# A change to a kernel

A Trainium2 kernel in Tile. Each change is traced through the code before it is run; then its result is given, and at the end why.

## The inputs

From the reference program:

~~~python
D_MODEL = 1024
BATCH = 1
SEQ = 512
DEPTH = 2
CHUNK = 64
Q_BLOCK = 128
A_WIDTH = D_MODEL // 2
CONV_WIDTH = 31
B_WIDTH = D_MODEL // 2
LRU_BLOCKS = 8
LRU_BLOCK_DIM = B_WIDTH // LRU_BLOCKS
LRU_CONV_WIDTH = 4
LRU_C = 8.0
IN_WIDTH = 2 * A_WIDTH + 2 * B_WIDTH
DIFF_HEADS = D_MODEL // 128
DIFF_HEAD_DIM = 64
DIFF_V_DIM = 2 * DIFF_HEAD_DIM
QK_WIDTH = DIFF_HEADS * 2 * DIFF_HEAD_DIM
V_WIDTH = DIFF_HEADS * DIFF_V_DIM
ROPE_THETA = 10000.0
D_FF = ((8 * D_MODEL // 3 + 255) // 256) * 256
LN_EPS = 1e-5
DN_ALPHA = (2 * DEPTH) ** 0.25
DN_BETA = (8 * DEPTH) ** -0.25
N_EVEN = (DEPTH + 1) // 2
N_ODD = DEPTH // 2
NEG_INF = -1e30
HEAD_DIM = 64
H_SB = 4
H_FOX = 4
H_MLA = 4
H_DIL = 4
N_HEADS_OUT = H_SB + H_FOX + H_MLA + H_DIL
D_MIX = N_HEADS_OUT * HEAD_DIM
MLA_Q_LORA = 256
MLA_KV_LORA = 128
MLA_NOPE = 64
MLA_ROPE = 32
MLA_V = HEAD_DIM
DIL_BRANCHES = ((128, 1), (512, 4), (2048, 16))
N_BR = len(DIL_BRANCHES)
N_SB = 3 * H_SB * HEAD_DIM
N_GROUPS = 4
TOP_K = 2
def setup_inputs(seed=0):
    out = dict(first_inputs(seed))
    for name, value in second_inputs(seed + 1).items():
        if name != "x":
            out[name + "_2"] = value
    return out
def setup_inputs(seed=0):
    import zlib
    import numpy as np
    out = dict(_drawn_inputs(seed))
    spreads = {}
    factors = {'even_b_in': 3.58,
     'even_conv_b': 4.077,
     'even_cnorm_g': 5.371,
     'even_cnorm_b': 6.999,
     'even_lru_conv_b': 3.647,
     'even_b_a': 42.303,
     'even_b_x': 33.098,
     'odd_subln_g': 5.683,
     'b_forget_2': 8.0,
     'g_cq_2': 8.0,
     'g_ckv_2': 5.064,
     'g_head_2': 3.994,
     'b_group_2': 23.966,
     'b_expert_2': 8.0}
    for name, (base, spread) in spreads.items():
        noise = np.random.default_rng([zlib.crc32(name.encode()), seed]).standard_normal(out[name].shape)
        drawn = base * np.exp(spread * noise) if base else spread * noise
        out[name] = __import__('jax').numpy.asarray(drawn.astype(out[name].dtype))
    for name, factor in factors.items():
        out[name] = (out[name] * factor).astype(out[name].dtype)
    return out
~~~

## The kernel

This version passes the check below. Parts that the changes do not touch are left out, as marked.

~~~python
import math
from types import SimpleNamespace
from functools import partial
from itertools import cycle
from contextlib import ExitStack, contextmanager, nullcontext
import numpy as np
import concourse.bass as bass
import concourse.tile as tile
from concourse import mybir
from concourse._compat import with_exitstack
F32 = mybir.dt.float32
F32R = mybir.dt.float32r
BF16 = mybir.dt.bfloat16
I32 = mybir.dt.int32
AF = mybir.ActivationFunctionType
ALU = mybir.AluOpType
AX = mybir.AxisListType.X
PSUM = bass.MemoryType.PSUM
DRAM = bass.MemoryType.DRAM
P = 128
T = 512
NT = T // P
D = 1024
KD = D // P
DFF = 2816
ALPHA = math.sqrt(2.0)
LN_EPS = 1e-5
LAMBDA_INIT = 0.8 - 0.6 * math.exp(-0.3)
NEG = -1e30
NE = 16
DE = 512
MAXB = NE + 7
SIZES = (16, 64, P)
SUREB = 8
# ... lines 35 to 41 stand in the diff
SBWAIT = 4.0
LONG = 5.5
L0ORDER = (0, 4, 5, 1, 6, 7, 2, 3)
MIX = dict(mm=2, s=2, t=2, o=2)
DIFF = dict(mm=2, s=2, t=2, o=2)
_COLS = {}
def _cols_layout():
    n = 0
    for name, c in (
        ("b_in", 16), ("conv_w", 124), ("conv_b", 4), ("cn_g", 4), ("cn_b", 4), ("lconv_w", 16),
        ("lconv_b", 4), ("b_a", 4), ("b_x", 4), ("lam", 4), ("subln", 1), ("g_cq", 4), ("g_ckv", 2),
        ("g_head", 16), ("b_forget", 2), ("ln_g", 64), ("ln_b", 64),
    ):
        _COLS[name] = n
        n += c
    return n
NCOLS = _cols_layout()
_CF = {}
def _consts():
    parts = []
    at = 0
    def add(name, a):
        nonlocal at
        a = np.asarray(a, np.float32).reshape(P, -1)
        _CF[name] = (at, a.shape[1])
        at += a.shape[1]
        parts.append(a)
    p = np.arange(P)
    f = np.arange(P)
    add("ident", np.eye(P))
    add("negtri", -(p[:, None] >= f[None, :]).astype(np.float32))
    add("sbmask", (p[:, None] < f[None, :]))
    pos = np.arange(T, dtype=np.float32)
    inv = np.float32(10000.0) ** (-np.arange(32, dtype=np.float32) / np.float32(32))
    ang = (pos[:, None] * inv[None, :].astype(np.float32)).astype(np.float32)
    cos, sin = np.cos(ang), np.sin(ang)
    add("cos", cos.T[p % 32])
    add("sin", sin.T[p % 32] * np.where(p % 64 < 32, -1.0, 1.0)[:, None])
    inv = np.float32(10000.0) ** (-np.arange(16, dtype=np.float32) / np.float32(16))
    ang = (pos[:, None] * inv[None, :].astype(np.float32)).astype(np.float32)
    add("cosm", np.cos(ang).reshape(NT, P, 16).transpose(1, 0, 2))
    add("sinm", np.sin(ang).reshape(NT, P, 16).transpose(1, 0, 2))
    add("iota", np.tile(f[None, :], (P, 1)))
    add("iota_p", p[:, None])
    add("hval", np.tile((np.arange(8) % 4)[None, :], (P, 1)))
    add("firstw", np.tile(np.array([4, 3, 2, 1])[None, :], (P, 1)))
    add("some", np.tile(128.0 * np.arange(4)[None, :] + 0.5, (P, 1)))
    add("full", np.tile(128.0 * np.arange(1, 4)[None, :] - 0.5, (P, 1)))
    neg = np.float32(NEG)
    c0 = _CF["iota"]
    at_masks = at
    q, k = p[:, None], f[None, :]
    add("m_causal", np.where(k <= q, 0, neg))
    add("m_strict_t", np.where(q < k, 0, neg))
    add("m_band", np.where(k >= q, 0, neg))
    add("m_mod4", np.where((k <= q) & ((q - k) % 4 == 0), 0, neg))
    add("m_chunk", np.where(q // 64 >= k // 64, 0, neg))
    add("m_all", np.full((P, P), neg))
    sel = np.zeros((P, 4, P), np.float32)
    for h in range(4):
        for r in range(3):
            sel[32 * r + h, h, :] = 1.0
    add("sel", sel)
    _CF["masks"] = (at_masks, at - at_masks)
    return np.concatenate(parts, axis=1)
CONSTS = _consts()
class _Net:
    def __init__(self, ctx, tc, a, out):
        self.ctx, self.tc, self.nc, self.a, self.out = ctx, tc, tc.nc, a, out
        nc = self.nc
        pool = lambda name, bufs=1, **kw: ctx.enter_context(tc.tile_pool(name=name, bufs=bufs, **kw))
        self.const = pool("const")
        self.keep = pool("keep")
        self.ring = pool("ring")
# ... lines 116 to 123 left out
        self.raws, self.parts = [], []
# ... lines 125 to 144 left out
    def load_masks(self):
# ... lines 146 to 148 left out
        with self.tc.tile_pool(name="init", bufs=1) as pool:
            raw = pool.tile([P, nm // 5], F32, name="rawc")
            for h in range(5):
                cs = slice(h * nm // 5, (h + 1) * nm // 5)
# ... lines 153 to 164 left out
    def uid(self, s):
        self.n += 1
        return f"{s}_{self.n}"
    def banks(self, **bufs):
        free = iter(range(8))
        self.bank = {tag: cycle([next(free) for _ in range(n)]) for tag, n in bufs.items()}
    def ps(self, tag):
        return self.psum.tile([P, T], F32, tag=f"bank{next(self.bank[tag])}", name=self.uid(tag))
    def sm(self, shape, dtype=F32, tag=None, bufs=None):
        tag = tag or "sm" + "x".join(map(str, shape)) + str(dtype)[-4:]
        return self.small.tile(shape, dtype, tag=tag, name=self.uid("sm"), bufs=bufs)
    def split(self, hi, lo, x, eng=None):
        ins = self.nc.scalar.activation(hi, x, AF.Copy)
        self.last_lo = (eng or self.nc.vector).tensor_sub(lo, x, hi)
        return ins
# ... lines 180 to 183 left out
    def ring_tiles(self, pool, raws, parts):
        self.raws = self.raws + [pool.tile([P, 2048], F32, name=self.uid("raw")) for _ in range(raws)]
        self.parts = self.parts + [tuple(pool.tile([P, 2048], F32R, name=self.uid("wpart")) for _ in range(2))
                                   for _ in range(parts)]
        self.at = [0, 0]
    @contextmanager
    def ring_order(self, order, pool=None):
        parts = self.parts
        more = [tuple(pool.tile([P, 2048], F32R, name=self.uid("wmore")) for _ in range(2))] if pool else []
        self.parts, self.at[1] = [(parts + more)[n] for n in order], 0
        yield
        self.parts, self.at[1] = parts, 0
    def after_norm(self, wait=True):
        return self.tc.issue_after(self.ln_end.ins) if wait and self.ln_end else nullcontext()
    def weights(self, ap, kk, meanwhile=None, wait=False, pieces=1):
        n = ap.shape[-1]
        raw = self.next_raw()
        hi, lo = self.parts[self.at[1] % len(self.parts)]
        self.at[1] += 1
        pieces = 4 if meanwhile else pieces
        for i in range(pieces):
            cs = slice(i * n // pieces, (i + 1) * n // pieces)
# ... lines 206 to 208 left out
            with self.after_norm(wait):
                self.split(hi[:, cs], lo[:, cs], raw[:, cs])
# ... lines 211 to 213 left out
        mm = self.nc.tensor.matmul
        mm(out, lhsT=ls[0], rhs=rs[0], start=start, stop=False)
        mm(out, lhsT=ls[0], rhs=rs[1], start=False, stop=False)
        mm(out, lhsT=ls[1], rhs=rs[0], start=False, stop=stop)
    def stationary(self, w, xT, cols, ps=None, toks=slice(0, T)):
        ps = self.ps("mm") if ps is None else ps
# ... lines 220 to 223 left out
    def stationary_group(self, items, xT, between=(), tags=("mm",) * 4):
        out = [self.ps(t) for _, t in zip(items, tags)]
        for toks in [slice(0, 256), slice(256, T)] if between else [slice(0, T)]:
# ... lines 227 to 231 left out
    def first_group(self, items, xT, rows):
        turn0, turn1, gain = self.late_ln(rows, on_pool=True)
# ... lines 234 to 237 left out
    def project(self, hT, chunks, kts, scale, tile_major):
        nc = self.nc
        for half in range(2):
            cs = slice(half * T, half * T + T)
# ... lines 242 to 250 left out
                    ps[i] = self.ps("mm")
# ... lines 252 to 262 left out
            x, ps = self.xs[i][:, half * T:half * T + T], self.ps("mm")
# ... lines 264 to 270 left out
                x, ps, n = self.xs[i][:, half * T:half * T + T], self.ps("mm"), chunks[half][1]
# ... lines 272 to 275 left out
    def ln_rows(self, li, t):
        self.nc.sync.dma_start(t, self.a["rows"][li:li + 1].to_broadcast([P, 2, D]))
# ... lines 278 to 295 left out
    def ln_norm(self, i, eps):
        *_, (rs, nm) = self.ln_scale(i, eps)
        self.nc.scalar.activation(self.xs[i], self.xs[i], AF.Identity, bias=nm, scale=rs)
    def ln_turned(self, i, li, bufs, bank="s"):
        nc = self.nc
        xT = self.xT
        for h in range(2):
# ... lines 303 to 306 left out
            for f in range(4):
                n, fs = 4 * h + f, slice(f * P, (f + 1) * P)
# ... lines 309 to 314 left out
            self.last_act = self.split(o[0], o[1], bufs[h].rearrange("p (f t) -> p f t", f=4))
# ... lines 316 to 322 left out
    def route_norm(self, l, li, steps):
        nc = self.nc
        mm = nc.tensor.matmul
        gb = self.ln_rows(li, self.raws[1].rearrange("p (a d) -> p a d", a=2))
        turned, stats = {}, {}
        def turn(i, h):
            ps, buf = self.ps("s"), self.grab()
            for f in range(4):
                fs = slice((4 * h + f) * P, (4 * h + f + 1) * P)
# ... lines 332 to 337 left out
        def logits(i):
# ... lines 339 to 342 left out
            self.drop(turned[i, 0], turned[i, 1])
# ... lines 344 to 354 left out
        for i in range(NT):
# ... lines 356 to 366 left out
            *_, stats[i] = self.ln_scale(i, LN_EPS)
# ... lines 368 to 385 left out
    def last_ln(self, add, g, b, eps):
        nc, pool = self.nc, self.nc.gpsimd
        def gain(eng, i, h, ops=(0, 1)):
            x, cs = self.x_halves(i)[h], slice(h * T, h * T + T)
# ... lines 390 to 416 left out
    def load_xT(self, g):
        x = self.xs[g]
        self.nc.sync.dma_start(x, self.a["xT"][:, 2 * g * T:(2 * g + 2) * T])
        for h in range(2):
            self.split(self.xT[0][:, 2 * g + h], self.xT[1][:, 2 * g + h], x[:, h * T:(h + 1) * T])
# ... lines 422 to 424 left out
    def ffn(self, l, li):
        nc, tc, a, xT = self.nc, self.tc, self.a, self.xT
        with tc.tile_pool(name=f"ffn{l}", bufs=1) as pool, self.ring_order(((0, 1, 2, 3), (2, 3, 0, 1))[l], pool):
            rows = pool.tile([P, 2, D], F32, name=self.uid("rows"))
            zeros = pool.tile([P, T], F32, name=self.uid("zeros"))
# ... lines 430 to 434 left out
            for g, n in enumerate(FG):
                hT = [pool.tile([P, n, T], F32R, tag=f"h{i}", name=self.uid("h")) for i in range(2)]
                m = 0
                while m < n:
# ... lines 439 to 441 left out
                    for j in range(step):
                        w = self.weights(a["gu"][l, m0 + m + j], KD, wait=not first, pieces=1 + first)
                        items += [(w, slice(0, P)), (w, slice(P, 2 * P))]
                    ps = self.first_group(items, xT, rows) if first else self.stationary_group(items, xT)
                    for j in range(step):
                        s = pool.tile([P, T], F32, tag="silu", name=self.uid("silu"), bufs=2)
                        nc.scalar.activation(s, ps[2 * j], AF.Silu)
                        nc.vector.tensor_mul(s, s, ps[2 * j + 1])
                        self.split(hT[0][:, m + j], hT[1][:, m + j], s)
# ... lines 451 to 462 left out
                if last:
                    self.finish_ln(gen, li, [rows[:, n // 2, n % 2 * T:n % 2 * T + T] for n in range(4)])
                else:
                    for _ in gen:
                        pass
                m0 += n
    def conv_lru(self, li):
        nc, tc, a, xT = self.nc, self.tc, self.a, self.xT
        with tc.tile_pool(name="l0", bufs=1) as pool:
# ... lines 472 to 474 left out
            for n, c in enumerate(L0ORDER):
# ... lines 476 to 479 left out
                ps = self.stationary_group([(w, slice(0, P)), (w, slice(P, 2 * P))], xT)
                if c < 4:
                    if taps:
                        taps.pop()()
# ... lines 484 to 492 left out
            taps.pop(0)()
            self.load_x()
            yT = self.xT
            for j in range(4):
                self.split(yT[0][:, 4 + j], yT[1][:, 4 + j], r.ge[j])
# ... lines 498 to 503 left out
    def conv_input(self, pool, j, pv, pg):
        nc = self.nc
        sg = pool.tile([P, T], F32, tag="sg", name=self.uid("sg"), bufs=2)
        nc.scalar.activation(sg, pg, AF.Sigmoid, bias=self.col("b_in", 4 + j))
        pad = pool.tile([P, T + 30], F32, tag="pad", name=self.uid("pad"), bufs=2)
# ... lines 509 to 511 left out
    def conv(self, pool, cv, j, pad):
        nc = self.nc
        w = lambda k: self.col("conv_w", j * 31 + k)
        ps = self.ps("to"[j % 2])
        n = T + PTAPS - 1
        pads = [pool.tile([P, T + 30], F32R, tag=f"pad{i}", name=self.uid("pad"))[:, :n] for i in range(2)]
        self.split(*pads, pad[:, :n])
        ws = [pool.tile([P, PTAPS], F32R, tag=f"taps{i}", name=self.uid("taps")) for i in range(2)]
        self.split(*ws, self.cols[:, _COLS["conv_w"] + j * 31:_COLS["conv_w"] + j * 31 + PTAPS])
        for k in range(PTAPS):
            d = [pool.tile([P, P], F32R, tag=f"diag{i}", name=self.uid("diag"), bufs=DIAGS) for i in range(2)]
# ... lines 523 to 530 left out
    def decay(self, pool):
        nc = self.nc
        lam = self.cols[:, _COLS["lam"]:_COLS["lam"] + 4]
        t = lambda: pool.tile([P, 4], F32, name=self.uid("dk"))
# ... lines 535 to 550 left out
    def lru_conv(self, pool, r, j, pr, pg):
        nc = self.nc
        pad = pool.tile([P, T + 3], F32, tag="bpad", name=self.uid("bpad"), bufs=2)
        nc.vector.memset(pad[:, :3], 0.0)
        nc.scalar.activation(pad[:, 3:], pr, AF.Identity, bias=self.col("b_in", 12 + j))
        nc.scalar.activation(r.ge[j], pg, AF.Gelu_apprx_tanh, bias=self.col("b_in", 8 + j))
        xc = r.xc[j]
        nc.vector.tensor_scalar(xc, pad[:, :T], self.col("lconv_w", j * 4), self.col("lconv_b", j),
                                op0=ALU.mult, op1=ALU.add)
        for k in range(1, 4):
            nc.vector.scalar_tensor_tensor(xc, pad[:, k:k + T], self.col("lconv_w", j * 4 + k), xc,
                                           op0=ALU.mult, op1=ALU.add)
    def lru_gates(self, pool, r, a):
        nc = self.nc
        wg = []
        for n, raw in (("w_a", r.gr[3]), ("w_x", r.gi[3])):
            hl = [pool.tile([P, T], F32R, name=f"{n}{i}") for i in range(2)]
            nc.scalar.dma_start(raw, a[n])
            self.split(*hl, raw)
            wg.append([x.rearrange("p (k n) -> p k n", k=4) for x in hl])
        for j in range(4):
            xh = [pool.tile([P, T], F32R, tag=f"xh{i}", name=self.uid("xh")) for i in range(2)]
            self.split(xh[0], xh[1], r.xc[j])
            for w, b, g in ((wg[0], "b_a", r.gr[j]), (wg[1], "b_x", r.gi[j])):
                ps = self.ps("s")
                self.mm3(ps, [h[:, j] for h in w], xh, True, True)
                nc.scalar.activation(g, ps, AF.Sigmoid, bias=self.col(b, j))
            nc.gpsimd.tensor_mul(r.gi[j], r.gi[j], r.xc[j])
    def lru(self, r, s_col):
        nc = self.nc
        for j in range(4):
            s = s_col[:, j:j + 1]
            nc.scalar.activation(r.aa[j], r.gr[j], AF.Exp, scale=s)
            nc.scalar.activation(r.gr[j], r.gr[j], AF.Tanh, scale=s)
        nc.scalar.preload_act_table_set("natural_log_exp_and_others")
        for j in range(4):
            u, th = r.xc[j], r.gr[j]
            nc.vector.tensor_mul(u, r.aa[j], r.aa[j])
            nc.vector.scalar_tensor_tensor(u, u, 1.0, th, op0=ALU.add, op1=ALU.mult)
            nc.vector.tensor_scalar(u, u, -1.0, 1e-36, op0=ALU.mult, op1=ALU.max)
            nc.scalar.activation(u, u, AF.Ln)
        for j in range(4):
            u = r.xc[j]
            nc.scalar.activation(u, u, AF.Exp, scale=0.5)
            nc.vector.tensor_mul(u, u, r.gi[j])
            nc.vector.tensor_tensor_scan(r.gr[j], r.aa[j], u, 0.0, op0=ALU.mult, op1=ALU.add)
            nc.vector.tensor_mul(r.ge[j], r.gr[j], r.ge[j])
    def conv_norm(self, pool, r, yT, meanwhile):
        nc = self.nc
        acc, rs, v, w = r.cv, r.aa[0], r.aa[1], r.aa[2]
        neg = pool.tile([P, P], F32, name="nmean")
        nc.vector.memset(neg, -1.0 / 512.0)
        pos = pool.tile([P, P], F32, name="pmean")
        nc.vector.memset(pos, 1.0 / 512.0)
        pm = self.ps("s")
        for j in range(4):
            nc.tensor.matmul(pm, lhsT=neg, rhs=acc[j], start=j == 0, stop=j == 3)
        pv = self.ps("s")
        for j in range(4):
            nc.vector.tensor_add(acc[j], acc[j], pm)
            sq = r.gr[j]
            nc.scalar.activation(sq, acc[j], AF.Square)
            nc.tensor.matmul(pv, lhsT=pos, rhs=sq, start=j == 0, stop=j == 3)
        meanwhile()
        nc.vector.tensor_scalar(v, pv, LN_EPS, None, op0=ALU.add)
        nc.scalar.activation(rs, v, AF.Ln)
        nc.scalar.activation(rs, rs, AF.Exp, scale=-0.5)
        nc.vector.tensor_mul(w, rs, rs)
        nc.vector.tensor_mul(w, w, v)
        nc.vector.tensor_scalar(w, w, -0.5, 1.5, op0=ALU.mult, op1=ALU.add)
        nc.vector.tensor_mul(rs, rs, w)
        for j in range(4):
            nc.vector.tensor_mul(acc[j], acc[j], rs)
            nc.scalar.activation(acc[j], acc[j], AF.Silu, scale=self.col("cn_g", j), bias=self.col("cn_b", j))
            self.split(yT[0][:, j], yT[1][:, j], acc[j])
    def diff_attention(self, li):
        nc, tc, a, xT = self.nc, self.tc, self.a, self.xT
# ... lines 628 to 633 stand in the diff
                              + [(a["o_out"][half, kg], 4) for kg in range(2) for half in range(2)])
            with tc.manual_schedule(engines={nc.tensor.engine}):
                qk = {}
                chunk = lambda h: h if h < 2 else h + 4
                w = [self.chunk(n) for n in range(2)]
                *turns, gain = self.late_ln(v[:, 2:])
                ps = self.stationary_group([(w[h], slice(j * P, j * P + P)) for h in range(2) for j in range(2)], xT,
                                           turns, ("mm", "mm", "t", "t"))
                for h in range(2):
                    self.done(h)
                    qk[h] = [self.rope_new(ps[2 * h + j]) for j in range(2)]
                nlam = self.diff_lambda(pool)
                gcol = pool.tile([P, 1], F32, name="gsub")
                nc.vector.tensor_scalar(gcol, self.col("subln"), 1.0 - LAMBDA_INIT, None, op0=ALU.mult)
                gain()
                self.weave(self.diff_values(v))
                heads = [self.diff_head(h, qk, v, nlam) for h in range(8)]
                steps = self.pipelined_heads(heads)
                n = 3 * 6 * NT
                self.weave(steps[:n], sum((self.diff_qk(h, h + 4, qk) for h in range(2, 8)), []))
                turned = lambda hs: sum((self.diff_turned(heads[h], h, gcol) for h in hs), [])
                out = self.out_add(xT, range(4), (12, 13), 0, ALPHA, True)
                self.weave(steps[n:], turned(range(4)) + out[:-HELD])
                self.weave(turned(range(4, 7)) + out[-HELD:] + turned([7]))
                last = lambda i: self.out_add(xT, range(4, 8), (14, 15), 0, 1.0, False, [i])
            self.finish_ln(self.tiles_of(last), li, [self.grab() for _ in range(4)])
    def diff_lambda(self, pool):
        nc = self.nc
        lv = pool.tile([P, 4, 64], F32, name="lv")
        nc.scalar.dma_start(lv.rearrange("p a b -> p (a b)"), self.a["lams"].to_broadcast([P, 256]))
        pr = pool.tile([P, 2, 64], F32, name="lp")
        nc.vector.tensor_mul(pr, lv[:, 0:4:2], lv[:, 1:4:2])
        s = pool.tile([P, 2], F32, name="ls")
        nc.vector.tensor_reduce(s, pr, axis=AX, op=ALU.add)
        nc.scalar.activation(s, s, AF.Exp)
        r = pool.tile([P, 1], F32, name="lneg")
        nc.vector.tensor_sub(r, s[:, 1:2], s[:, 0:1])
        nc.vector.tensor_scalar(r, r, -LAMBDA_INIT, None, op0=ALU.add)
        return r
    def diff_qk(self, h, chunk, qk):
        ps = {}
        def column(j, k):
            self.pump()
            if k == 0:
                ps[j] = self.ps("mm")
            self.mm3(ps[j], [t[:, k, j * P:(j + 1) * P] for t in self.chunk(chunk)], [t[:, k] for t in self.xT],
                     k == 0, k == KD - 1)
            if k == KD - 1:
                if j:
                    self.done(chunk)
                qk.setdefault(h, []).append(self.rope_new(ps[j]))
        return [(0.65, partial(column, j, k)) for j in range(2) for k in range(KD)]
    def diff_values(self, v):
        ps = {}
        def f(half, i, k):
            self.pump()
            if k == 0:
                ps[0] = self.ps("mm")
            n = 2 + 2 * half + k // 4
            self.mm3(ps[0], [t[:, k, i * P:(i + 1) * P] for t in self.xT], [t[:, k % 4] for t in self.chunk(n)],
                     k == 0, k == KD - 1)
            if i == NT - 1 and k % 4 == 3:
                self.done(n)
            if k == KD - 1:
# ... lines 698 to 706 stand in the diff
        r = SimpleNamespace()
        def scores(i):
            if i == 0:
                r.den, r.rd = self.sm([P, 2, NT]), self.sm([P, 2, NT])
            q, k = qk[h]
# ... lines 712 to 720 stand in the diff
                nc.vector.tensor_scalar(nm[:, m:m + 1], mx[:, m:m + 1], -0.125, None, op0=ALU.mult)
                pm.append(self.grab())
# ... lines 723 to 729 stand in the diff
            nc.vector.scalar_tensor_tensor(pm[0][:, :n], pm[1][:, :n], cc, pm[0][:, :n], op0=ALU.mult, op1=ALU.add)
            self.drop(pm[1])
            return pm[0], i + 1
        def values(i, at):
            if i == 0:
                r.o = self.ps("o")
            for j in range(i + 1):
                mm(r.o[:, i * P:(i + 1) * P], lhsT=at[:, j * P:(j + 1) * P], rhs=v[:, j, h * P:(h + 1) * P],
                   start=j == 0, stop=j == i)
            if i < NT - 1:
                return
            o = r.o.rearrange("p (i c) -> p i c", i=NT)
            r.out, ss, rd = self.grab(), self.sm([P, NT]), r.rd[:, 0]
            out = r.out.rearrange("p (i c) -> p i c", i=NT)
            nc.scalar.activation(out, o, AF.Square)
            nc.vector.tensor_reduce(ss, out, axis=AX, op=ALU.add)
            for _ in range(2):
                nc.vector.tensor_mul(ss, ss, rd)
            nc.vector.tensor_scalar(ss, ss, 1.0 / P, LN_EPS, op0=ALU.mult, op1=ALU.add)
            self.rsqrt(ss, NT)
            nc.vector.tensor_mul(ss, ss, rd)
            nc.vector.tensor_mul(out, o, ss.unsqueeze(2).to_broadcast([P, NT, P]))
        r.units = [(i, scores, values) for i in range(NT)]
        return r
    def pipelined_heads(self, heads):
        return self.pipelined([u for r in heads for u in r.units],
                              lambda i, s, v: (0.48 * (i + 1), 0.11 * (i + 1), 0.22 * (i + 1)),
                              lambda i, s, v: s(i), lambda i, s, v, at: v(i, at))
    def diff_turned(self, r, h, gcol):
        def f():
            pt = self.ps("t")
            for i in range(NT):
                self.nc.tensor.transpose(pt[:, i * P:(i + 1) * P], r.out[:, i * P:(i + 1) * P], self.ident)
            self.split_scaled(self.xT[0][:, h], self.xT[1][:, h], pt, gcol)
            self.drop(r.out)
        return [(0.43, f)]
    def tiles_of(self, steps):
        for i in range(NT):
            for _, f in steps(i):
                f()
            yield i,
    def split_scaled(self, hi, lo, ps, g):
        nc = self.nc
        nc.scalar.activation(hi, ps, AF.Copy, scale=g)
        nc.vector.scalar_tensor_tensor(lo, ps, g, hi, op0=ALU.mult, op1=ALU.subtract)
    def weave(self, *lists):
        at = []
        for n, steps in enumerate(lists):
            total, t = sum(s[0] for s in steps) or 1.0, 0.0
            for m, (c, f, *_) in enumerate(steps):
                at.append((t / total, n, m, f))
                t += c
        for _, _, _, f in sorted(at, key=lambda x: x[:3]):
            f()
    def fill(self, steps, others):
        t, end = 0.0, []
        def other():
            for n, (c, f, *need) in enumerate(others):
                if not need or need[0] < len(end) and t >= end[need[0]] + LONG:
                    del others[n]
                    f()
                    return c
        for c, f, need, after in steps:
            ready = 0.0 if need is None else end[need] + after
            while t < ready:
                d = other()
                if d is None:
                    break
                t += d
            t = max(t, ready)
            f()
            t += c
            end.append(t)
        for _, f, *_ in others:
            f()
    def grab(self):
        return self.free.pop(0)
    def drop(self, *bufs):
        self.free += bufs
    def chunks_start(self, chunks):
# ... lines 810 to 812 left out
        for n in range(len(self.parts)):
            self.done(n - len(self.parts))
        self.hold = False
        for _ in range(4):
# ... lines 817 to 823 left out
    def done(self, n):
        n += len(self.parts)
        if n >= len(self.chunk_aps):
            return
        def half(h):
            raw = self.chunk_raw[n]
            m = raw.shape[-1]
            cs = slice(h * m // 2, (h + 1) * m // 2)
            with self.after_norm(n >= 2):
                self.split(*[t[:, cs] for t in self.parts[n % len(self.parts)]], raw[:, cs])
            if h:
                kk = self.chunk_aps[n][1]
                self.chunk_w[n] = [t[:, :m].rearrange("p (k n) -> p k n", k=kk) for t in self.parts[n % len(self.parts)]]
                self.chunk_fetch(n + RAW)
        self.pending += [lambda: half(0), lambda: half(1)]
    def pump(self):
        if self.pending and not self.hold:
            self.pending.pop(0)()
# ... lines 842 to 845 left out
    def mixing(self, l, li):
        nc, tc, a, xT = self.nc, self.tc, self.a, self.xT
        small = self.small
        with tc.tile_pool(name=f"mix{l}", bufs=1) as pool, tc.tile_pool(name=f"mixs{l}", bufs=4) as self.small:
            self.pool = pool
            tiles = lambda n, shape: [pool.tile([P] + shape, F32, name=self.uid("mx")) for _ in range(n)]
# ... lines 852 to 863 left out
            rows = self.quads[-1].rearrange("p (a b) t -> p a (b t)", a=2)
            with tc.manual_schedule(engines={tc.nc.tensor.engine}):
                *turns, gain = self.late_ln(rows, "t")
                s1 = self.section(xT, (0, 1, 2), rope=True, classes=True, first=turns)
                self.weave(s1.steps)
                gain()
                s2 = self.section(xT, (3, 4, 5), rope=True, classes=True)
# ... lines 871 to 882 left out
                merged = self.merge_branches((n1, n2, d0))
                sba = self.stick_breaking(sb)
                n = 16
                others = mla.steps + fox.steps[:n]
                for m, (_, f) in enumerate(merged.steps):
                    others.insert(16 + 4 * m, (0.0, f))
                self.fill(sba.steps, others)
                heads = self.mla_heads(l, mla)
                self.weave(heads.steps, fox.steps[n:])
                oT = self.xT
                half = lambda t, o: lambda h: t.qk[64 * (h % 2):64 * (h % 2) + 64, o + h // 2]
                ma = self.softmax_heads(heads, lambda h: heads.qT[:96, h], lambda h: heads.kT[:96, h], 96.0 ** -0.5, None,
                                        lambda: self.quads.extend((heads.qT, heads.kT)))
                fa = self.softmax_heads(fox, half(fox, 0), half(fox, 2), 1.0, mla, lambda: self.quads.append(fox.qk))
                both = self.pipelined(ma.units + fa.units, lambda h, i, *_: (0.3 * (i + 1), 0.11 * (i + 1), 0.21 * (i + 1)),
                                      lambda h, i, s, v: s(h, i), lambda h, i, s, v, at: v(h, i, at))
                ma_end = 3 * len(ma.units) + 2
                after_ma = lambda steps: [(c, f, ma_end) for c, f in steps]
                self.fill(both, after_ma(self.heads_transposed(l, 2, ma, oT))
                          + self.heads_transposed(l, 3, merged, oT) + self.heads_transposed(l, 0, sba, oT)
                          + self.out_add(oT, (6, 7, 0, 1), (17, 18), 0, ALPHA, True)
                          + after_ma(self.out_add(oT, (4, 5), (19, 20), 0, 1.0, False, range(2))))
                self.moe_first(l, li)
                add = lambda kts, k0, i: [f for _, f in self.out_add(oT, kts, (19, 20), k0, 1.0, False, [i])]
                more = [f for i in (2, 3) for f in add((4, 5), 0, i)]
                n = len(more) // 2
                steps = [f for _, f in self.heads_transposed(l, 1, fa, oT)]
                for f in more[:n] + steps + more[n:]:
                    f()
                self.route_norm(l, li, lambda i: add((2, 3), 2, i))
        self.small = small
    def section(self, xT, ids, rope=False, classes=False, first=None):
        nc = self.nc
        r = SimpleNamespace(steps=[])
        ps = {}
        def column(j, k, toks):
            self.pump()
            if (j, k) == (0, 0) and toks.start == 0:
                r.qk = self.quads.pop(0)
            if k == 0 and toks.start == 0:
                ps[j] = self.ps("s" if first and j > 1 else "mm")
            w, o = self.chunk(ids[j // 2]), j % 2 * P
            self.mm3(ps[j][:, toks], [t[:, k, o:o + P] for t in w], [t[:, k, toks] for t in xT], k == 0, k == KD - 1)
            if k < KD - 1 or toks.stop < T:
                return
            if j % 2:
                self.done(ids[j // 2])
            if rope:
                self.rope2(ps[j], r.qk[:, j], classes)
            elif j < 2:
                nc.scalar.activation(r.qk[:, j], ps[j], AF.Copy, scale=0.125)
            else:
                nc.vector.tensor_copy(r.qk[:, j], ps[j])
        def value(i, k):
            self.pump()
            if (i, k) == (0, 0):
                r.v = self.vs.pop(0)
            if i % 2 == 0 and k == 0:
                ps["v"] = self.ps("mm")
            toks = slice(i, T, 4) if classes else slice(i * P, (i + 1) * P)
            o = i % 2 * 256
            self.mm3(ps["v"][:, o:o + 256], [t[:, k, toks] for t in xT], [t[:, k] for t in self.chunk(ids[2])],
                     k == 0, k == KD - 1)
            if k == KD - 1 and i % 2:
                nc.scalar.activation(r.v[:, i - 1:i + 1, :, 0:64],
                                     ps["v"].rearrange("p (i h d) -> p i h d", i=2, h=4), AF.Copy)
                if i == NT - 1:
                    self.done(ids[2])
        for toks in [slice(0, 256), slice(256, T)] if first else [slice(0, T)]:
            for j in range(4):
                if first and toks.start == 0 and 1 <= j <= 2:
                    r.steps.append((0.8, first[j - 1]))
                r.steps += [(0.65, partial(column, j, k, toks)) for k in range(KD)]
# ... lines 956 to 962 stand in the diff
            nc.scalar.activation(sh[o:o + 32], ps[o + 32:o + 64], AF.Copy)
            nc.vector.tensor_copy(sh[o + 32:o + 64], ps[o:o + 32])
# ... lines 965 to 970 stand in the diff
        nc.vector.tensor_add(out, *u)
        self.drop(sh, t)
    def exp_rows(self, s, nm, scale, n):
        nc = self.nc
        r = s.rearrange("p (n c) -> p n c", n=n)
        mx = self.sm([P, n])
        nc.vector.tensor_reduce(mx, r, axis=AX, op=ALU.max)
        nc.vector.tensor_scalar(nm, mx, -scale, None, op0=ALU.mult)
        w = s.shape[-1]
        p = self.grab()
        for j in range(n):
            cs = slice(j * (w // n), (j + 1) * (w // n))
            nc.scalar.activation(p[:, cs], s[:, cs], AF.Exp, bias=nm[:, j:j + 1], scale=scale)
        return p
    def transposed(self, p, n):
        nc = self.nc
        pt = self.ps("t")
        for c in range(n):
            nc.tensor.transpose(pt[:, c * P:(c + 1) * P], p[:, c * P:(c + 1) * P], self.ident)
        at = self.grab()
        nc.scalar.activation(at[:, :n * P], pt[:, :n * P], AF.Copy)
        self.drop(p)
        return at
    def pipelined(self, units, cost, scores, values):
        p, at, steps, place = {}, {}, [], {}
        def s(n):
            p[n] = scores(*units[n])
        def t(n):
            at[n] = self.transposed(*p.pop(n))
        def v(n):
            b = at.pop(n)
            values(*units[n], b)
            self.drop(b)
        kinds = (s, None, 0.0), (t, s, 2.4), (v, t, 1.0)
        for n in range(len(units) + 2):
            for k, (f, before, after) in enumerate(kinds):
                m = n - k
                if 0 <= m < len(units):
                    place[f, m] = len(steps)
                    steps.append((cost(*units[m])[k], partial(f, m), place.get((before, m)), after))
        return steps
    def dilated(self, br, sec):
        nc = self.nc
        mm = nc.tensor.matmul
        r = SimpleNamespace()
        o = {}
        def begin(h):
            if not hasattr(r, "out"):
                r.out = self.outs.pop(0)
                r.nd = r.out.rearrange("p (i h c) -> p i h c", i=NT, h=4)
                r.ns = self.sm([P, 4, NT], tag="dnm", bufs=2)
            rows = slice(64 * (h % 2), 64 * (h % 2) + 64)
            return sec.qk[rows, h // 2], sec.qk[rows, 2 + h // 2]
        def end(h):
            nc.scalar.activation(r.nd[:, :, h, 0:65], o[h][:, :260].rearrange("p (i c) -> p i c", i=NT), AF.Copy)
            if h == 3:
                nc.vector.tensor_copy(r.nd[:, :, :, 65], r.ns.rearrange("p h i -> p i h"))
                self.vs.append(sec.v)
        def scores(h):
            q, k = begin(h)
            s = self.ps("s")
            for i in range(NT):
                cs = slice(i * P, (i + 1) * P)
                mm(s[:, cs], lhsT=q[:, cs], rhs=k[:, cs], start=True, stop=False)
                mm(s[:, cs], lhsT=self.identb, rhs=self.mask("m_causal" if br == 1 else "m_mod4"), start=False, stop=True)
            if h == 3:
                self.quads.append(sec.qk)
            return self.exp_rows(s, r.ns[:, h], 0.125, NT), NT
        def values(h, at):
            o[h] = self.ps("o")
            for i in range(NT):
                mm(o[h][:, i * 65:i * 65 + 65], lhsT=at[:, i * P:(i + 1) * P], rhs=sec.v[:, i, h], start=True, stop=True)
            end(h)
        def scores2(h, i2):
# ... lines 1045 to 1075 left out
    def natural(self, d):
        nc = self.nc
        buf = self.dram.tile([T, 264], F32, name=self.uid("perm"))
        nc.gpsimd.dma_start(buf.rearrange("(j r) c -> j (r c)", r=4), d.out)
        r = SimpleNamespace(out=self.outs.pop(0))
# ... lines 1081 to 1120 left out
    def heads_tile(self, r, out=None):
        r.out = self.outs.pop(0) if out is None else out
        r.o4 = r.out[:, :1024].rearrange("p (i h c) -> p i h c", i=NT, h=4)
    def head_norm(self, o, den, out):
        nc = self.nc
        buf, ss = self.grab(), self.sm([P, NT])
# ... lines 1127 to 1129 left out
        self.drop(buf)
        r = self.sm([P, NT])
        if den is not None:
            nc.vector.reciprocal(r, den)
            for _ in range(2):
# ... lines 1135 to 1153 left out
        ps = {}
# ... lines 1155 to 1157 left out
                ps[0] = self.ps("mm")
# ... lines 1159 to 1166 left out
    def mla_project(self, l, xT, ids):
        nc = self.nc
        r = SimpleNamespace(steps=[], mt=[])
        ps = {}
        def column(i, k):
# ... lines 1172 to 1175 left out
                ps[i] = self.ps("mm")
            w = self.chunk(ids[k // 4])
            self.mm3(ps[i][:, :420], [t[:, k, i * P:(i + 1) * P] for t in xT], [t[:, k % 4] for t in w], k == 0, k == 7)
            if k == 7:
                m, junk = self.grab(), self.grab()
# ... lines 1181 to 1183 left out
                self.drop(junk)
# ... lines 1185 to 1204 left out
    def mla_heads(self, l, mla):
# ... lines 1206 to 1208 left out
        def normed(f):
            if f == 0:
                r.cT, r.u = ([self.grab() for _ in range(3)] for _ in range(2))
# ... lines 1212 to 1219 left out
        def forget():
            self.forget_row(l, mla)
            self.drop(*mla.mt)
            r.qT, r.kT, r.v = self.quads.pop(0), self.quads.pop(0), self.vs.pop(0)
        def project(i):
            cs = slice(i * P, (i + 1) * P)
# ... lines 1226 to 1229 left out
            qkt[i] = q, k = self.grab(), self.grab()
# ... lines 1231 to 1237 left out
        def turned(i):
            for b, dst in zip(qkt[i], (r.qT, r.kT)):
# ... lines 1240 to 1243 left out
                self.drop(b)
            if i == NT - 1:
                self.drop(*r.cT, *r.u)
# ... lines 1247 to 1253 left out
    def rope_rows(self, eng, i, out, x):
        n = x.shape[1]
        cm, sn = (self.c(k)[:, 16 * i:16 * i + 16].unsqueeze(1).to_broadcast([P, n, 16]) for k in ("cosm", "sinm"))
        t = [self.sm([P, n, 16]) for _ in range(4)]
# ... lines 1258 to 1264 left out
    def forget_row(self, l, mla):
# ... lines 1266 to 1269 left out
        bufs = [self.grab() for _ in range(3)]
# ... lines 1271 to 1280 left out
        mla.crow = cp = self.pool.tile([96, T], BF16, tag="cp", name=self.uid("cp"))
# ... lines 1282 to 1287 left out
        self.drop(*bufs)
    def softmax_heads(self, sec, q, k, scale, row, end):
        nc = self.nc
        mm = nc.tensor.matmul
# ... lines 1292 to 1318 left out
    def stick_breaking(self, sec):
        nc = self.nc
        mm = nc.tensor.matmul
# ... lines 1322 to 1324 left out
        def scores(u):
            h, j = units[u]
            rows = slice(64 * (h % 2), 64 * (h % 2) + 64)
            q, k = sec.qk[rows, h // 2], sec.qk[rows, 2 + h // 2]
# ... lines 1329 to 1331 left out
            e = sp[h, j] = self.grab()
# ... lines 1333 to 1338 left out
            if 0 < j < NT - 1:
                a = later[h, j] = self.grab()
# ... lines 1341 to 1344 left out
        def sums(u):
            h, j = units[u]
            n = T - j * P
            s = ss.pop(u)
# ... lines 1349 to 1353 left out
            wt[h, j] = self.grab()
            nc.scalar.activation(wt[h, j][:, :n], s[:, :n], AF.Exp)
            if j < NT - 1:
                self.drop(sp.pop((h, j)), later.pop((h, j + 1)))
        def values(h):
# ... lines 1359 to 1363 left out
            self.drop(*[wt.pop((h, i)) for i in range(NT)])
# ... lines 1365 to 1380 left out
    def moe(self, l, li, last):
        nc, tc = self.nc, self.tc
        self.xd = self.dram.tile([T, D], F32, name=self.uid("xd"))
        with tc.tile_pool(name=f"moe{l}", bufs=1) as self.pool:
            self.xg = self.pool.tile([P, D], F32, name=self.uid("xg"))
            ring = self.raws, self.parts
            self.ring_tiles(self.pool, 1, 1)
            halves = [r[:, n * D:(n + 1) * D] for r in self.raws[1:] for n in range(2)]
            more = [self.pool.tile([P, D], F32, name=self.uid("raw")) for _ in range(6)]
            self.halves += halves[2:] + more + halves[:2]
            tile_ = lambda shape, dt, name: self.pool.tile(shape, dt, name=self.uid(name))
            self.gT, self.hT = ([tile_([P, k, P], F32R, name) for _ in range(2)] for k, name in ((KD, "gT"), (4, "hT")))
# ... lines 1393 to 1396 left out
            for c in range(2):
                self.parts.append([t[:, 4 * c:4 * c + 4].rearrange("p k n -> p (k n)") for t in free])
            with tc.tile_pool(name=f"last{l}", bufs=1) as rp:
                self.last_rows = rp.tile([P, 2, D], F32, name="rows") if last else None
# ... lines 1401 to 1406 left out
        self.raws, self.parts = ring
        if not last:
            with tc.tile_pool(name=f"turn{l}", bufs=1) as pool:
                self.finish_ln(((add(i, 0), add(i, 1), i)[2:] for i in range(NT)), li,
                               [pool.tile([P, T], F32, name=self.uid("turn")) for _ in range(4)], eps)
# ... lines 1412 to 1417 left out
    def moe_split(self, q, eng=None):
        n = q % 2 * D
        self.split(*[t[:, n:n + D] for t in self.parts[q // 2]], self.halves[q], eng)
    def moe_part(self, i, k):
        return [t[:, k * T:(k + 1) * T] for t in self.parts[i]]
# ... lines 1423 to 1473 left out
    def moe_block(self, b):
# ... lines 1475 to 1479 left out
        was, fetch_was = self.moe_turns(b - 1) if b else (None, None)
# ... lines 1481 to 1492 left out
        p1, p3, py = self.ps("mm"), [self.ps("mm"), self.ps("o")], [self.ps("mm") for _ in range(2)]
        h, hT, y, gT = self.h, self.hT, self.y, self.gT
        cs = [slice(0, 256), slice(256, T)]
        pt = self.ps("t")
        def up(p, i, k, cols=slice(0, T)):
# ... lines 1498 to 1502 left out
        def parts(n):
            self.split(hT[0][:, 2 * n:2 * n + 2], hT[1][:, 2 * n:2 * n + 2],
# ... lines 1505 to 1520 left out
        for k in range(KD):
            up(p3[1], 2, k, cs[1])
            if k == 5:
                turn(0)
                parts(0)
# ... lines 1526 to 1535 left out
        parts(1)
        replace([11])
        for n, ps in enumerate(turned):
            self.split(*[t[:, 4 * n:4 * n + 4] for t in gT], ps)
# ... lines 1540 to 1550 left out
    def moe_last(self):
        ps = [[self.ps("mm") for _ in range(2)] for _ in range(NT)]
# ... lines 1553 to 1559 left out
    def route(self, pool):
        nc = self.nc
        v = nc.vector
        t = lambda shape, dt=F32, pool=pool: pool.tile([P] + list(shape), dt, name=self.uid("rt"))
        bc = lambda x, n, shape: x.unsqueeze(n).to_broadcast([P] + list(shape))
        mm = nc.tensor.matmul
# ... lines 1566 to 1592 left out
        m2, _, place = first_max(rest)
# ... lines 1594 to 1596 left out
        before = self.ps("mm")[:, :80]
# ... lines 1598 to 1600 left out
        before = before.rearrange("p (i e) -> p i e", e=NE)
# ... lines 1602 to 1611 left out
        with self.tc.manual_schedule(engines={v.engine, nc.tensor.engine}):
# ... lines 1613 to 1615 left out
            def tokens(h):
                ps = self.ps("s")
                for f in range(4):
                    fs = slice((4 * h + f) * P, (4 * h + f + 1) * P)
                    for i in range(NT):
                        mm(ps[:, f * P:(f + 1) * P], lhsT=self.xs[i][:, fs], rhs=first[:, i], start=i == 0, stop=i == NT - 1)
                return partial(self.split, *[g[:, 4 * h:4 * h + 4] for g in self.gT], ps.rearrange("p (f t) -> p f t", f=4))
            split = [tokens(0)]
            nb, end, one, st = (t([NE]) for _ in range(4))
# ... lines 1625 to 1648 left out
            for h in range(2):
                c = slice(4 * h, 4 * h + 4)
                v.tensor_tensor(L[:, c], bc(self.c("iota"), 1, [4, P]), bc(rk[:, c], 2, [4, P]), op=ALU.is_equal)
            pi = self.ps("mm")
# ... lines 1653 to 1655 left out
            split.append(tokens(1))
            self.route_table(t, bc, nb, end, one, st, split[0])
            sv, ch, pc = t([MAXB]), t([MAXB]), t([3, MAXB])
            v.tensor_copy(pc, pi[:, :n].rearrange("p (a b) -> p a b", a=3))
            self.gidx, self.sidx, self.size = (t([MAXB], I32, self.pool) for _ in range(3))
# ... lines 1661 to 1668 left out
            split[1]()
# ... lines 1670 to 1672 left out
            total = self.ps("mm")[:, :MAXB]
# ... lines 1674 to 1691 left out
            pg = self.ps("mm")
# ... lines 1693 to 1706 left out
    def moe_first(self, l, li):
        nc = self.nc
        self.l = l
        buf = self.grab()
# ... lines 1711 to 1717 left out
        ps = self.ps("o")[:, :40]
# ... lines 1719 to 1772 left out
def _layout(i):
# ... lines 1774 to 1840 left out
    rows = []
    for l in range(2):
        rows += [i["mix_ln_g"][l], i["mix_ln_b"][l], i["ffn_ln_g"][l], i["ffn_ln_b"][l]]
    for l in range(2):
        rows += [i["ln1_g_2"][l], i["ln1_b_2"][l], i["ln2_g_2"][l], i["ln2_b_2"][l]]
    put("ln_g", np.stack(rows[0::2]))
    put("ln_b", np.stack(rows[1::2]))
    o["cols"] = cols
    o["rows"] = np.stack(rows).reshape(-1, 2, D)
# ... lines 1850 to 1863 left out
~~~

## The check

Each version is built for the chip and then run in the instruction-level simulator with its race detector on. The run must end, and the outputs must be finite and agree with the reference within bounds. A version can fail by a data race, a semaphore race, a deadlock, NaN or inf, wrong values, a read of memory that it has not written, or a refusal by the build. The simulator fills memory that was never written with NaN and refuses most reads of bytes that still belong to an earlier tile. Tile gives a tile its slot at its first write; tiles of one tag take their slots in the order in which the code first writes them, while other ready work may be reordered; a deadlock over slots is found when the kernel is built. The race detector takes semaphore waits and drains, with what follows from them, as order. Queue order serves between TensorE's matmuls and transposes, except in the row-tile case below; on another engine it does not order a compute instruction's write after an earlier compute instruction's read, whatever the distance. It also counts as data races, when nothing orders them, two engines on one PSUM bank and 32-partition quadrant, reads included; two matmuls from different row tiles of one tiling mode into one bank and quadrant; and two Pool instructions in which different Q7 cores both read or both write the same 16 partitions, the cores being counted from each operand's start partition. A wait on an engine's compute instruction covers its earlier compute instructions. Most reads of SBUF or PSUM bytes last written under another tensor's name are refused, padding included.

## Change 1, to the kernel above

~~~diff
--- before.py
+++ after.py
@@ -35,7 +35,8 @@
 FG = (7, 7, 8)
 RAW, PARTS = 2, 3
 NBUF = 15
-DBUF = 24
+DBUF = 14
+RBUF = 14
 HELD = 4
 PTAPS = 11
 DIAGS = 4
@@ -628,6 +629,7 @@
         with tc.tile_pool(name="l1", bufs=1) as pool, self.ring_order((2, 3, 0, 1), pool):
             v = pool.tile([P, NT, D], F32, name="v")
             self.free = [pool.tile([P, T], F32, name=self.uid("df")) for _ in range(DBUF)]
+            self.free_r = [pool.tile([P, T], F32R, name=self.uid("dr")) for _ in range(RBUF)]
             self.chunks_start([(a["o_qk"][h], KD) for h in range(2)]
                               + [(a["o_v"][half, kg], 4) for half in range(2) for kg in range(2)]
                               + [(a["o_qk"][h], KD) for h in range(2, 8)]
@@ -698,9 +700,9 @@
                 self.nc.scalar.activation(v[:, i, half * T:(half + 1) * T], ps[0], AF.Copy)
         return [(0.65, partial(f, half, i, k)) for half in range(2) for i in range(NT) for k in range(KD)]
     def rope_new(self, ps):
-        out = self.grab()
-        self.rope2(ps, out, False)
-        return out
+        hl = self.free_r.pop(0), self.free_r.pop(0)
+        self.rope2(ps, hl, False, True)
+        return hl
     def diff_head(self, h, qk, v, nlam):
         nc = self.nc
         mm = nc.tensor.matmul
@@ -712,9 +714,11 @@
             n = (i + 1) * P
             s = [self.ps("s")[:, :n] for _ in range(2)]
             mx, nm, pm = self.sm([P, 2]), self.sm([P, 2]), []
+            for a, b in ((0, 0), (0, 1), (1, 0)):
+                for m in range(2):
+                    rows = slice(64 * m, 64 * m + 64)
+                    mm(s[m], lhsT=q[a][rows, i * P:n], rhs=k[b][rows, :n], start=not (a or b), stop=False)
             for m in range(2):
-                rows = slice(64 * m, 64 * m + 64)
-                mm(s[m], lhsT=q[rows, i * P:n], rhs=k[rows, :n], start=True, stop=False)
                 mm(s[m][:, i * P:n], lhsT=self.identb, rhs=self.mask("m_chunk"), start=False, stop=True)
             for m in range(2):
                 nc.vector.tensor_reduce(mx[:, m:m + 1], s[m], axis=AX, op=ALU.max)
@@ -723,7 +727,7 @@
                 nc.scalar.activation(pm[m][:, :n], s[m], AF.Exp, bias=nm[:, m:m + 1], scale=0.125,
                                      accum_out=r.den[:, m, i:i + 1])
             if i == NT - 1:
-                self.drop(q, k)
+                self.free_r += [*q, *k]
             rd, cc = r.rd[:, :, i], self.sm([P, 1])
             nc.vector.reciprocal(rd, r.den[:, :, i])
             nc.vector.scalar_tensor_tensor(cc, r.den[:, 0, i:i + 1], nlam, rd[:, 1:2], op0=ALU.mult, op1=ALU.mult)
@@ -956,7 +960,7 @@
         for i in range(NT):
             r.steps += [(0.33, partial(value, i, k)) for k in range(KD)]
         return r
-    def rope2(self, ps, out, classes):
+    def rope2(self, ps, out, classes, parts=False):
         nc = self.nc
         sh, t = self.grab(), self.grab()
         for o in (0, 64):
@@ -965,6 +969,11 @@
         nc.gpsimd.tensor_mul(sh, sh, self.c("sin"))
         nc.vector.tensor_mul(t, ps, self.c("cos"))
         u = (t, sh)
+        if parts:
+            nc.vector.tensor_add(t, *u)
+            self.split(*out, t)
+            self.drop(sh, t)
+            return
         if classes:
             out = out.rearrange("p (r j) -> p j r", r=4)
             u = [x.rearrange("p (j r) -> p j r", r=4) for x in u]
~~~

### Trace

**Step 1. The hunks, in order.**
- Constants: `DBUF` 24 to 14, and new `RBUF = 14`.
- `diff_attention`: a second list, `self.free_r`, of 14 tiles `[P, T]` F32R in pool `l1`.
- `rope_new`: pops two F32R tiles and calls `rope2(ps, hl, False, True)`; it returns a (hi, lo) pair.
- `diff_head.scores`: one F32 matmul per m becomes three F32R matmuls per m, interleaved over m, with the two mask matmuls last. These use the two `s` banks.
- Release: `self.free_r += [*q, *k]`.
- `rope2`: a `parts` branch that adds in place into `t`, splits, drops and returns.

**Step 2. Does `free_r` ever run dry while the code is traced?** Each head holds four tiles. Heads 0 and 1 take 8 of 14, leaving 6.

`steps[:72]` covers rounds n = 0..24, since 1 + 2 + 23*3 = 72. Its cost is s 29.28 + t 6.6 + v 12.32 = 48.2. Head h is released in `scores(3)`, which starts at (8.1h + 3.43)/48.2: 0.071, 0.239, 0.407, 0.575, 0.743, 0.911. The other list has 96 equal steps. Head h pops for q at (16(h-2)+7)/96 and for k at (16(h-2)+15)/96.

- First trips: release of head 0 at 0.071 leaves 10 free; head 2 pops at 0.073 and 0.156 leave 8, then 6.
- Next: release at 0.2392 leaves 10; head 3 pops at 0.2396 and 0.323 leave 8, 6.
- Middle: head 4 pops q at 0.4063 before the release at 0.4073, giving 4, then 8, then 6 after k.
- Last: head 7 pops q at 0.906 (4 free), the release at 0.911 gives 8, and k at 0.990 leaves 6.

The minimum is 4, so the list never empties. At most 10 of the 14 are in use.

**Step 3. Do 14 F32 buffers suffice for `grab`?** In round n, `scores` takes two with p(n-1) and at(n-2) live, so the count is 4, then 3 after `self.drop(pm[1])`. A rope between steps adds `sh` and `t`, making 5. Finished outputs of heads 0 to 4 stay held until `diff_turned`, so the first weave reaches about 10. In the second weave `turned(range(4))` comes early and returns outputs as heads 5 to 7 add theirs. `finish_ln` asks for 4 after `turned([7])`. No printed path reaches 14. The body of `out_add` is left out.

**Step 4. Are the split operands defined and legal?** `nc.vector.tensor_mul(t, ps, cos)` writes `t`, and the Pool multiply writes `sh`. `tensor_add(t, t, sh)` reads and writes the same elements of `t`. `split(*out, t)` then writes hi on ScalarE and lo on VectorE from `t` and hi, all in SBUF at partition 0. Both halves are fully written before `scores` reads `q[a][rows, i * P:n]`. `sh` and `t` are dropped only after the split is traced, and Tile's recorded accesses order any reuse. `mixing` calls `rope2` with three arguments, so `parts` is False there.

**Step 5. Do the scores accumulate correctly?** For i = 0, n = 128: (0,0) starts `s[0]` and `s[1]`, (0,1) and (1,0) add, and the mask adds with `stop=True`. `start=not (a or b)` is True only for (0,0). At i = 3, n = 512 fills one 2 KiB bank exactly. PSUM in the Trainium skill says a `first_mm` clears bits over its own bank and written quadrants. `DIFF` gives `s=2`, so m = 0 and m = 1 have separate banks, and interleaving clears neither partial sum. The product lacks only lo*lo, which is the scheme `mm3` uses.

**Step 6. Do two row tiles meet in one bank?** Rows 0:64 write only `s[0]` and rows 64:128 only `s[1]` within a unit. The mask has K = 128 and is full-array, not another tile of the 64-row mode. A reuse of a bank comes after the max and Exp reads of it. The row tiles therefore do not collide. The Trainium skill states no ban on float32r operands at partition 64.

**Step 7. Does pool `l1` still fit?** The lists grow from 24 to 28 tiles of 2048 bytes, so by 8192 bytes per partition. That calls for the sum, in bytes per partition.
- `l1`: 28*2048 = 57344; `v` 4*1024*4 = 16384; `ring_order(..., pool)` adds one pair of `[P, 2048]` F32R = 16384; `lv` 1024, `lp` 512, and about 100 for `ls`, `lneg`, `gsub`. Together about 91748.
- Ring: index 3 in the order (2, 3, 0, 1), with one pair added, needs three ring pairs, matching `PARTS = 3`: 3*16384 = 49152. With `RAW = 2`, and `self.raws[1]` in use, raws are 2*8192 = 16384. Together 65536.
- Residual and turned input: four `xs` of `[P, 1024]` F32 = 16384; `xT` as two `[P, 8, 512]` F32R = 32768. Together 49152.
- Constants: the columns before the masks are 384 + 1024 + 128 + 128 + 20 = 1684, so 6736 bytes in F32; masks have 1280 columns, 2560 bytes if BF16; `cols` is 337 columns, 1348 bytes; `identb` about 256. Together about 10900.

The sum is 91748 + 65536 + 49152 + 10900 = 217336, before the small pool.

**Step 8. Against which limit?** SBUF in the Trainium skill gives 224 KiB active less 16 KiB descriptor scratch, about 208 KiB or 212992 bytes. The sum exceeds it by about 4.3 KB. With 24 tiles it is 209144, which fits with about 3.8 KB spare.

Is the estimate of the persistent part inflated? The allocations at lines 116 to 144 are left out. The shapes used by `load_xT`, `ring_order` and `c("cos")` need these bytes, though. A cross-check is `l0`. Assuming six groups of four `[P, T]` tiles (49152), its gate, pad, tap, diagonal and mean tiles bring it to about 83.4 KB. With the same persistent 125.6 KB that gives about 209 KB, also just under the limit. Removing the masks entirely would save only 2560 bytes, less than the excess.

**Step 9. Can the tiles share slots?** Each list comprehension gives every tile its own name through `self.uid`, and no `tag`, in a pool with `bufs=1`. All 28 are written in turn because `pop(0)` takes from the front and releases append at the back. They coexist with `v`, the extra weight pair and `xT`, so the build has to place all of them.

**Step 10. Weighing.** Lists, accumulation, row tiles and split operands close on the printed lines. The four extra tiles push `l1` past the SBUF budget, and that is met at build time, before any instruction runs. The remaining doubt is the left-out allocations, since the excess is only about 4 KB. The forecast is a build refusal for lack of space.

Verdict before the run: the build refuses it (chance of passing: 24 in 100).

### Result

The version was refused by the build.

~~~text
ValueError: Not enough space for pool "l1" with 89.59375 kb per partition, max_allocated=0 in MemoryType.SB. There was 83.0625 kb per partition left
  Pool allocated at kernel.py:629
  line 1870, in kernel: tile_net(tc, args, out)
~~~

## Trying a fix

Steps 7 and 8 found this fault: `RBUF = 14` beside `DBUF = 14` makes 28 tiles of 2 KB where 24 stood. Pool "l1" asks for 89.59375 kb with 83.0625 kb left, an excess of 6.53125 kb, so four tiles must go. Step 2's peak of 10 held F32R tiles lets `RBUF` supply them.

~~~diff
--- before.py
+++ after.py
@@ -37,5 +37,5 @@
 NBUF = 15
 DBUF = 14
-RBUF = 14
+RBUF = 10
 HELD = 4
 PTAPS = 11
~~~

Pool "l1" drops by 8 kb to 81.59375 kb, leaving 1.46875 kb. The new risk is `free_r` with no spare: at each q pop of heads 4 to 7 two older heads hold 8 and the pop takes the last 2, then a release returns 4 before the k pop. The F32 list keeps its 14. What remains is a fault that the refusal hid, such as in the 64-row F32R matmuls; their banks stay separate per row tile. Chance of passing: 85 in 100.

The patched version passed the check.

The run confirms that 24 tiles fit and that 10 F32R tiles last through the build and the simulated run; the patched version was not run on a chip. The patch cures the fault and keeps the whole split into hi and lo parts. It gives up four F32R buffers, and with them the slack of `free_r`. Cutting `DBUF` instead is another place; its need rests partly on the left-out body of `out_add`.

## Why change 1 failed

The deciding rule comes from the message: a pool must fit in what is left of SBUF. The list comprehensions name each tile through `self.uid` and pass no tag, so in a `bufs=1` pool no two share a slot. Before the change, the single list of 24 tiles kept `l1` within that room.

The build refuses the version, so no program exists.

The trace in hindsight. Steps 7 to 9 decided it. The 91748 bytes of step 7, given as approximate, are 91744 in the message.

Step 8 is false in "With 24 tiles it is 209144, which fits with about 3.8 KB spare": the spare is 85056 − 83552 = 1504 bytes. Its "about 4.3 KB" excess comes from a sum without the small pool; the message gives 6688.

The persistent part rested on left-out allocations, and the `l0` cross-check on an assumed six groups. The message settles that doubt.

The counts of step 2 hold on recounting: at least 4 of 14 free, hence 0 of 10 in the patched version. Its pass supports steps 3 to 6 in the simulator.

To carry over. When a change adds a second list of tiles, each under a name of its own and with no tag, to a `bufs=1` pool, compare the combined count with the old one and add up the whole pool in bytes against the space left, even if the first list was cut. Here 14 + 14 replaced 24, and those four extra tiles exceeded the room.
